# A change to a kernel

A Trainium2 kernel in raw Bass. Each change is traced through the code before it is run; then its result is given, and at the end why.

## The inputs

From the reference program:

~~~python
D_MODEL = 1024
BATCH = 1
SEQ = 256
DEPTH = 2
CTX_LEN = 256
GRID_W = 64
Q_BLOCK = 128
ROPE_THETA = 10000.0
EPS = 1e-6
MLA_HEADS = 6
MLA_Q_RANK = 256
MLA_KV_RANK = 128
MLA_NOPE = 64
MLA_ROPE = 32
MLA_V = 64
MLA_WIDTH = MLA_HEADS * MLA_V
GQA_HEADS = 6
GQA_KV_HEADS = 2
GQA_HEAD_DIM = 64
GQA_WIDTH = GQA_HEADS * GQA_HEAD_DIM
CONV_CH = 256
CONV_K = 31
MIX_WIDTH = MLA_WIDTH + GQA_WIDTH + CONV_CH
L_MLA_KV = 0
L_MLA_KR = L_MLA_KV + MLA_KV_RANK
L_GQA_K = L_MLA_KR + MLA_ROPE
L_GQA_V = L_GQA_K + GQA_KV_HEADS * GQA_HEAD_DIM
KV_COLS = L_GQA_V + GQA_KV_HEADS * GQA_HEAD_DIM
OFF_MLA_Q = 0
OFF_KV = OFF_MLA_Q + MLA_Q_RANK
OFF_GQA_Q = OFF_KV + KV_COLS
OFF_CONV = OFF_GQA_Q + GQA_WIDTH
OFF_GATE = OFF_CONV + 2 * CONV_CH
IN_COLS = OFF_GATE + MIX_WIDTH
N_MIXERS = 3
DA_HEADS = 8
DA_HEAD_DIM = 64
DA_V_DIM = 2 * DA_HEAD_DIM
ROPE_F = DA_HEAD_DIM // 4
FN_GROUPS = 8
FN_GROUP_DIM = D_MODEL // FN_GROUPS
HY_ORDER = 2
HY_EMB = 33
HY_BANDS = (HY_EMB - 1) // 2
def setup_inputs(seed=0):
    out = dict(first_inputs(seed))
    for name, value in second_inputs(seed + 1).items():
        if name != "x":
            out[name + "_2"] = value
    return out
def setup_inputs(seed=0):
    import zlib
    import numpy as np
    out = dict(_drawn_inputs(seed))
    spreads = {}
    factors = {'ctx': 3.001,
     'norm_w': 5.288,
     'b_mod': 4.539,
     'mla_q_norm': 7.526,
     'mla_kv_norm': 8.0,
     'gqa_q_norm': 8.0,
     'gqa_k_norm': 8.0,
     'conv_dw_b': 8.0,
     'conv_ln_w': 8.0,
     'conv_ln_b': 8.0,
     'conv_pw_b': 8.0,
     'norm1_g_2': 8.0,
     'norm2_g_2': 3.69,
     'attn_lq1_2': 5.543,
     'attn_lk1_2': 8.0,
     'attn_subln_g_2': 8.0,
     'fnet_b_o_2': 7.095,
     'final_g_2': 2.839}
    for name, (base, spread) in spreads.items():
        noise = np.random.default_rng([zlib.crc32(name.encode()), seed]).standard_normal(out[name].shape)
        drawn = base * np.exp(spread * noise) if base else spread * noise
        out[name] = __import__('jax').numpy.asarray(drawn.astype(out[name].dtype))
    for name, factor in factors.items():
        out[name] = (out[name] * factor).astype(out[name].dtype)
    return out
~~~

## The kernel

This version passes the check below. Parts that the changes do not touch are left out, as marked.

~~~python
from contextlib import ExitStack
import math
import numpy as np
import concourse.bass as bass
from concourse import mybir
F32 = mybir.dt.float32
F32R = mybir.dt.float32r
I32 = mybir.dt.int32
U32 = mybir.dt.uint32
ALU = mybir.AluOpType
ACT = mybir.ActivationFunctionType
AX_X = mybir.AxisListType.X
P = 128
D = 1024
KT = D // P
LAT = 256
TOK = 512
# ... lines 18 to 29 left out
D_FF = 3584
FF_TILES = D_FF // P
# ... lines 32 to 36 left out
SLOT = 4096
RING = 4
MOE_RING = 7
HALF = SLOT // 2
HI_RING = 3
DVE_SHARE = 1664
FF_CHUNKS = D_FF // 512
R_NORM, R_N1, R_N2, R_FB, R_FINAL, R_FINAL2, R_C, R_BMOD, R_ADA, R_ALL = 0, 2, 4, 6, 7, 8, 9, 13, 19, 31
S_MQ, S_MKV, S_GQ, S_GK, S_DWB, S_LNW, S_LNB, S_PWB, S_SUB, S_ALL = 0, 4, 6, 8, 10, 14, 18, 22, 26, 27
# ... lines 46 to 48 left out
def constant_table():
# ... lines 50 to 79 left out
    norm = 1.0 / math.sqrt(LAT * P)
# ... lines 81 to 91 left out
class Turns:
    def __init__(self):
        self.g = 0
    def next(self):
        b, n = self.g % 8, self.g // 8
        self.g += 1
        return b, n
# ... lines 99 to 127 left out
def build(nc, a, table, out, dumps=None):
    chunks = weight_chunks(a)
    index = {}
    for i, (name, _) in enumerate(chunks):
        index.setdefault(name, []).append(i)
    landed_at, total = [], [0] * RING
    for i, (_, parts) in enumerate(chunks):
# ... lines 135 to 137 left out
    with ExitStack() as ctx:
        def sb(name, shape, dt=F32):
            return ctx.enter_context(nc.sbuf_tensor(name, shape, dt))
        def sem(name):
            return ctx.enter_context(nc.semaphore(name))
        S_SCRATCH = 21400
        with ExitStack() as under:
            ring, H, modrow, scratch = [under.enter_context(nc.sbuf_tensor(name, shape, F32)) for name, shape in (
                ("ring", [P, RING * SLOT]), ("H", [P, KT, TOK]), ("modrow", [P, 2, 512]), ("scratch", [P, S_SCRATCH]))]
        ring_r, H_r, modrow_r, scratch_r = [sb(name, shape, F32R) for name, shape in (
# ... lines 148 to 153 left out
        mod = [sb(f"mod{m}", [P, (24, 24, 48, 48)[m], 2]) for m in range(4)]
# ... lines 155 to 167 left out
        def view(off, *shape, memory=scratch):
            n = int(np.prod(shape))
            assert off + n <= S_SCRATCH, (off, shape)
            v = memory[:, off:off + n]
            if len(shape) == 2:
                return v.rearrange("p (a b) -> p a b", a=shape[0])
            if len(shape) == 3:
                return v.rearrange("p (a b c) -> p a b c", a=shape[0], b=shape[1])
            return v
        xin = view(0, 4, D)
        rows = view(4096, D)
# ... lines 179 to 195 left out
        KR = view(18552, TOK)
        SIG = view(19064, TOK)
        ROTS = view(19576, TOK)
        XIN2 = view(3072, 2, D)
        Q2 = view(0, DA_HEADS, TOK)
        K2 = view(4096, DA_HEADS, TOK)
        V2 = view(8192, 4, D)
        PR2 = view(12288, 2, 2, TOK)
        PT2 = view(14336, 4, LAT)
# ... lines 205 to 210 stand in the diff
        HE = view(M0 + 2048, KT, SLOTS, memory=scratch_r)
        HE_LO = modrow_r[:, :, :]
        PICK = view(M0 + 3072, 2, 2, P)
        PGT = view(M0 + 3584, LAT)
        SIL = cond[:, :, :, :].rearrange("p a b c -> p (a b c)")
        HIDDEN = view(M0 + 3840, 512)
        HT = view(M0 + 4352, 2, 4, SLOTS, memory=scratch_r)
        HT_LO = view(M0 + 5376, 2, 4, SLOTS, memory=scratch_r)
# ... lines 219 to 240 left out
        bank = [ctx.enter_context(nc.psum_tensor(f"bank{b}", [P, 512], F32)) for b in range(8)]
# ... lines 242 to 248 left out
        bank_ready = [sem(f"bank_ready{b}") for b in range(8)]
        bank_taken = [sem(f"bank_taken{b}") for b in range(8)]
        pass_ready = [sem(f"pass_ready{b}") for b in range(8)]
        pass_taken = [sem(f"pass_taken{b}") for b in range(8)]
        weights_landed = [sem(f"weights_landed{s}") for s in range(MOE_RING)]
        weights_used = [sem(f"weights_used{s}") for s in range(MOE_RING)]
# ... lines 255 to 262 left out
        pool_chain = sem("pool_chain")
        cond_ready = sem("cond_ready")
        squares_ready = sem("squares_ready")
        seed_ready = sem("seed_ready")
# ... lines 267 to 272 stand in the diff
        prob_ready = sem("prob_ready")
        conv0_ready = sem("conv0_ready")
        conv1_ready = sem("conv1_ready")
        conv_sq = sem("conv_sq")
# ... lines 277 to 284 left out
        hi_ready = sem("hi_ready")
        lo_ready = sem("lo_ready")
        lo_rest_ready = sem("lo_rest_ready")
        hi_used = sem("hi_used")
        tokens_hi_ready = sem("tokens_hi_ready")
        hidden_hi_ready = sem("hidden_hi_ready")
# ... lines 291 to 300 left out
        def attention_steps(units, fill):
# ... lines 302 to 315 left out
            yield "mod second", fill[-1]
        def unit1(l, u):
            per = 4 if l == 0 else 2
            stream = u % per // 2
            return u // per, stream, u % 2, (TOK, LAT)[stream]
        def norm_params(i):
            return [(TOK, 0, 1, 0, R_NORM), (TOK, 1, 1, 0, R_NORM + 1), (LAT, None, None, None, R_FINAL),
                    (TOK, 2, 1, 0, R_N1), (LAT, 2, 4, 3, R_N2), (LAT, 3, 1, 0, R_N1 + 1),
                    (LAT, 3, 4, 3, R_N2 + 1), (LAT, None, None, None, R_FINAL2)][i]
        def squares(i):
            return view(10752 if i < 5 else 12288, KT, TOK)
        def layer_specs(l):
            nq = queries(l)
            return [([SQ[:, 0, 0:nq], SQ[:, 1, 0:nq]], 1, 1, nq), ([SQ[:, 2, :]], 2, 1, TOK),
                    ([SQ[:, 3, :]], 3, 2, TOK)] + [([SQ[:, 4 + j, 0:nq]], 3, 2, nq) for j in range(3)]
        def conv_specs(l):
            return [([PR[:, 0, c, 0:queries(l)] for c in range(2)], 1, 1, queries(l))]
        DA_SPECS = [([Q2[:, h, 0:LAT]], 2, 1, LAT) for h in range(DA_HEADS)]
        def spec_columns(specs):
            at, c = [], 0
            for _, _, nb, n in specs:
# ... lines 337 to 339 left out
        def moe_order():
            order = []
            for i in range(FF_CHUNKS):
                order.append(("w1", i))
                order.append(("w3", i))
                if i:
                    order.append(("w2", i - 1))
            return order + [("w2", FF_CHUNKS - 1)]
        def moe_source(kind, e, i):
            w = a[f"moe_{kind}_2"][0]
            if kind == "w2":
                return w[bass.ds(e, 1), 512 * i:512 * i + 512, :].rearrange("e (k p) n -> p (e k) n", p=P)
            return w[bass.ds(e, 1), :, 512 * i:512 * i + 512].rearrange("e (k p) n -> p (e k) n", p=P)
        def moe_slot(s, kind):
            v = ring[:, s * SLOT:(s + 1) * SLOT] if s < RING else scratch[:, (s - RING) * SLOT:(s - RING + 1) * SLOT]
# ... lines 355 to 360 stand in the diff
            s, off = h // 2 % MOE_RING, h % 2 * HALF
            memory, s = (in_ring, s) if s < RING else (in_scratch, s - RING)
            return memory[:, s * SLOT + off:s * SLOT + off + HALF]
        def raw_half(h):
            return half_slot(h, ring, scratch)
        def low_half(h):
            return half_slot(h, ring_r, scratch_r)
# ... lines 368 to 411 left out
        def _(sp):
            sp.dma_start(xin[:, 0:2, :], a["x"][0].rearrange("(t p) d -> p t d", p=P)).then_inc(x_landed, 16)
            sp.dma_start(xin[:, 2:4, :], a["ctx"][0].rearrange("(t p) d -> p t d", p=P)).then_inc(x_landed, 16)
            for i, (_, parts) in enumerate(chunks):
                s = i % RING
                if i >= RING:
                    sp.wait_ge(weights_used[s], i // RING)
                for src, width, off in parts:
                    k = src.shape[1]
                    dst = ring[:, s * SLOT + off:s * SLOT + off + k * width].rearrange("p (k n) -> p k n", k=k)
                    sp.dma_start(dst, src).then_inc(weights_landed[s], 16)
            def pass_loads(e, it):
                for c, (kind, i) in enumerate(moe_order()):
                    s = c % MOE_RING
                    sp.wait_ge(weights_used[s], it * 3 + (used_base[s] + c // MOE_RING))
                    sp.dma_start(moe_slot(s, kind), moe_source(kind, e, i)).then_inc(weights_landed[s], 16)
# ... lines 428 to 438 left out
        def _(pool):
# ... lines 440 to 445 left out
            for l in range(2):
# ... lines 447 to 453 left out
                product = H[:, 6, 0:queries(l)].rearrange("p (s t) -> p s t", s=ns)
                for i in range(CONV_K):
                    src = UP[:, 0, 0:ns, i:i + LAT]
                    tap = taps[:, 0, CONV_K * l + i:CONV_K * l + i + 1]
                    if i == 0:
                        link(nc.gpsimd.tensor_scalar(acc, src, tap, svec[:, S_DWB + 2 * l:S_DWB + 2 * l + 1],
                                                     ALU.mult, ALU.add))
                        continue
                    link(nc.gpsimd.tensor_scalar(product, src, tap, None, ALU.mult))
                    last = nc.gpsimd.tensor_tensor(acc, acc, product, ALU.add)
                    if i < CONV_K - 1:
                        link(last)
                    else:
                        last.then_inc(conv0_ready, 1)
            pool.wait_ge(list_ready, 1)
# ... lines 469 to 475 stand in the diff
        @block.tensor
        def _(pe):
            t = Turns()
            taken_chunks = [0]
            release = []
            counts = {"h": 0, "squares": 0, "roots": 0}
            def product(out_, w, x_, first, last):
                m = nc.tensor.matmul(out_, w, x_, start=first, stop=last)
# ... lines 484 to 489 stand in the diff
                    pe.wait_ge(bank_taken[b], n)
                return b, n
            def group(parts, out_of):
                b, _ = start()
                for i, (w, x_) in enumerate(parts):
                    m = product(out_of(bank[b]), w, x_, i == 0, i == len(parts) - 1)
                m.then_inc(bank_ready[b], 1)
            def chunk(name, k=KT, width=512, off=0):
                i = taken_chunks[0]
                assert chunks[i][0] == name, (chunks[i][0], name)
                taken_chunks[0] += 1
                pe.wait_ge(weights_landed[i % RING], landed_at[i])
                s0 = (i % RING) * SLOT
                return i % RING, ring[:, s0:s0 + k * width].rearrange("p (k n) -> p k n", k=k)
            def transposes(parts):
                b, _ = start()
                for dst, src, n in parts(bank[b]):
                    m = nc.tensor.transpose(dst, src, ident[0:n, 0:n])
                m.then_inc(bank_ready[b], 1)
            def mod_first(m, c):
                s, w = chunk(f"mod{m}.{c}")
                b, _ = start()
# ... lines 512 to 515 left out
                last.then_inc(bank_ready[b], 1)
# ... lines 517 to 519 left out
            def mod_pair(what, mc):
# ... lines 521 to 525 left out
                else:
                    rb, rn = row_turn[mc]
                    b, _ = start()
# ... lines 529 to 532 left out
                    last.then_inc(bank_ready[b], 1)
            def norm(i):
                n_tok, m = norm_params(i)[:2]
                banks = [start()[0] for _ in range(n_tok // P)]
                for k in range(KT):
                    counts["squares"] += 1
                    pe.wait_ge(squares_ready, counts["squares"])
                    for tt, b in enumerate(banks):
                        last = product(bank[b][:, 0:1], squares(i)[:, k, P * tt:P * tt + P],
                                       tab[:, T_RED:T_RED + 1], k == 0, k == KT - 1)
                        if k == KT - 1:
                            last.then_inc(bank_ready[b], 1)
                spread_roots([(None, 0, 1, n_tok)])
            def spread_roots(specs):
                counts["roots"] += 1
                pe.wait_ge(root_ready, counts["roots"])
                for c0, (_, _, nb, n) in zip(spec_columns(specs)[0], specs):
                    b, _ = start()
# ... lines 551 to 556 left out
                    last.then_inc(bank_ready[b], 1)
            def sums_of_squares(specs):
                b, _ = start()
# ... lines 560 to 564 left out
                last.then_inc(bank_ready[b], 1)
            def h_tiles():
                counts["h"] += KT
                pe.wait_ge(h_ready, counts["h"])
            def columns(w, c0, width, rhs, out_of=None):
                group([(w[:, k, c0:c0 + width], rhs(k)) for k in range(w.shape[1])],
                      out_of or (lambda bk: bk[0:width, 0:rhs(0).shape[-1]]))
            def layer1(l):
# ... lines 573 to 586 left out
                b, _ = start()
# ... lines 588 to 591 left out
                last.then_inc(bank_ready[b], 1)
# ... lines 593 to 648 left out
                for what, u in attention_steps((24, 12)[l], FILL[l]):
# ... lines 650 to 654 left out
                    pair, stream, qt, keys = unit1(l, u)
                    q0, k0 = LAT * stream + P * qt, TOK - keys
                    if what == "scores":
                        for i in range(2):
                            b, _ = start()
# ... lines 660 to 667 left out
                            m.then_inc(bank_ready[b], 1)
                    else:
# ... lines 670 to 676 left out
                        if qt == 1:
                            b, _ = start()
# ... lines 679 to 691 left out
                            last.then_inc(bank_ready[b], 1)
# ... lines 693 to 762 left out
            for what, u in attention_steps(2 * DA_HEADS, FILL[2]):
                if what.startswith("mod"):
                    mod_pair(what, u)
                elif what == "scores":
                    h, qt = u // 2, u % 2
                    for i in range(2):
                        b, _ = start()
                        r = slice(64 * i, 64 * i + 64)
                        product(bank[b][:, :], Q2[r, h, P * qt:P * qt + P], K2[r, h, :], True, True)\
                            .then_inc(bank_ready[b], 1)
                elif what == "values":
# ... lines 774 to 778 left out
                    if qt == 1:
                        b, _ = start()
# ... lines 781 to 783 left out
                        last.then_inc(bank_ready[b], 1)
# ... lines 785 to 790 left out
            for c in range(2):
                s, w = chunk(f"wo{c}")
                for j in range(4):
                    columns(w, P * j, P, lambda k: H[:, k, 0:LAT])
# ... lines 795 to 814 stand in the diff
            for g in range(KT):
                f_turns.append((t.g % 8, t.g // 8))
                b, _ = start()
                for tt in range(2):
                    last = product(bank[b][:, LAT * tt:LAT * tt + LAT], H[:, g, P * tt:P * tt + P],
                                   tab[:, T_DFT:T_DFT + 2 * P], True, True)
                last.then_inc(bank_ready[b], 1)
# ... lines 822 to 847 left out
            b, _ = start()
            nc.tensor.matmul(bank[b][0:1, 0:OVER], tab[0:EXPERTS, T_PART:T_PART + 1], SELR[0:EXPERTS, :],
                             start=True, stop=True)
            nc.tensor.matmul(bank[b][0:1, 3:4], tab[0:EXPERTS, T_ONES:T_ONES + 1], OVR[0:EXPERTS, :],
                             start=True, stop=True).then_inc(bank_ready[b], 1)
            for i in range(4):
                tt, half = i // 2, i % 2
# ... lines 855 to 860 left out
            for _ in range(HI_RING):
                pe.sem_inc(hi_used, 1)
            assert not release
            pe.wait_ge(list_ready, 1)
            passes = pe.value_load(LIST[0:1, 11:12], min_val=EXPERTS, max_val=EXPERTS + OVER)
            with pe.Fori(0, passes) as j:
                halves = iter(half_chunks())
# ... lines 868 to 881 stand in the diff
                        for k in range(4):
                            kk = 4 * half + k
                            last = split_product(bank[b][:, :], [x_[:, kk, :] for x_ in (HE, HE_LO)],
                                                 [x_[:, k, :] for x_ in w], kk == 0, kk == KT - 1)
                        release.append(hi_used)
                    release.append(weights_used[at[kind, i] % MOE_RING])
                    last.then_inc(pass_ready[b], 1)
                at = {c: n_ for n_, c in enumerate(moe_order())}
                pe.wait_ge(pick_ready, j + 1)
                for half in range(2):
                    pe.wait_ge(pass_taken[5 + half], j * 2 + 1)
# ... lines 893 to 897 left out
                    last.then_inc(pass_ready[5 + half], 1)
# ... lines 899 to 904 left out
                for i in range(FF_CHUNKS + 1):
# ... lines 906 to 917 left out
                    if i:
# ... lines 919 to 922 left out
                        for wh in range(2):
                            w = split_half("w2", i - 1)
                            for q in range(2):
                                qq = 2 * wh + q
                                for half in range(2):
# ... lines 928 to 932 left out
                                    if i == FF_CHUNKS and qq == 3:
                                        last.then_inc(pass_ready[3 + half], 1)
# ... lines 935 to 938 left out
                for n, (b, per, use) in enumerate(((5, 2, 2), (6, 2, 2), (7, 2, 2), (2, 8, 8))):
                    pe.wait_ge(pass_taken[b], j * per + use)
                    for kk in range(2):
                        f = P * (2 * n + kk)
                        last = product(bank[b][:, LAT * kk:LAT * kk + LAT], YS[:, f:f + P], PGT, True, True)
                        if release and kk == 0:
                            last.then_inc(release.pop(0), 1)
# ... lines 946 to 949 left out
            for i in range(4):
                tt, half = i // 2, i % 2
# ... lines 952 to 959 left out
        def _(act):
# ... lines 961 to 970 left out
            def take(func, dst, src, b, n, **kw):
                act.wait_ge(bank_ready[b], n + 1)
                nc.scalar.activation(dst, src, func, **kw).then_inc(bank_taken[b], 1)
            def copy_and_square(dst, dsq, src, b, n):
                act.wait_ge(bank_ready[b], n + 1)
# ... lines 976 to 987 left out
            def norm(i, written):
                n_tok, m, _, shift, _ = norm_params(i)
                for k in range(KT):
                    if written:
                        act.wait_ge(bank_taken[written[k][0]], written[k][1] + 1)
                    nc.scalar.activation(squares(i)[:, k, 0:n_tok], X[:, k, 0:n_tok], ACT.Square).then_inc(squares_ready, 1)
                t.skip(n_tok // P)
                seed(n_tok // P)
                rb, rn = t.next()
                if m is None:
                    return
                for k in range(KT):
                    if k < KT - 1:
                        counts["scaled"] += 1
# ... lines 1002 to 1013 stand in the diff
                    b, n = t.next()
                    copy_and_square(dst, SQ[:, j, 0:w], bank[b][:, 0:w], b, n)
                b, n = t.next()
                take(ACT.Copy, KR[64:96, :], bank[b][64:96, :], b, n)
                b, n = t.next()
                copy_and_square(KG[:, 0, :], SQ[:, 3, :], bank[b][:, :], b, n)
                b, n = t.next()
                take(ACT.Copy, VG, bank[b][:, :].rearrange("p (t d) -> p t d", t=4), b, n)
# ... lines 1022 to 1044 left out
                def exps(u, turns):
                    _, _, _, keys = unit1(l, u)
                    act.wait_ge(max_ready, 24 * l + u + 1)
                    for i, (b, n) in enumerate(turns):
                        nc.scalar.activation(PR[:, u % 2, i, 0:keys], bank[b][:, 0:keys], ACT.Exp,
                                             scale=QK ** -0.5 if unit1(l, u)[0] < 3 else GQA_D ** -0.5,
                                             bias=nbias[:, u % 2, i:i + 1], accum_out=rsum[:, u % 2, i:i + 1])\
                            .then_inc(bank_taken[b], 1)
                for what, u in attention_steps((24, 12)[l], FILL[l]):
# ... lines 1054 to 1058 left out
                    pair, stream, qt, keys = unit1(l, u)
                    if what == "scores":
                        waiting.append((u, [t.next(), t.next()]))
# ... lines 1062 to 1082 left out
                for c in range(2):
                    last = nc.scalar.activation(CONV[:, c, 0:nq], CONV[:, c, 0:nq], ACT.Silu,
                                                bias=svec[:, S_LNB + 2 * l + c:S_LNB + 2 * l + c + 1])
# ... lines 1086 to 1093 left out
            for s in range(2):
                nc.scalar.activation(cond[:, s, :, 0:2], vec[:, :, R_C + 2 * s:R_C + 2 * s + 2],
                                     ACT.Silu).then_inc(cond_ready, 1)
# ... lines 1097 to 1104 left out
            act.wait_ge(bank_ready[x[0][0]], x[0][1] + 1)
# ... lines 1106 to 1123 left out
            def exps2(u, turns):
                act.wait_ge(max_ready, 36 + u + 1)
                for i, (b, n) in enumerate(turns):
                    nc.scalar.activation(PR2[:, u % 2, i, :], bank[b][:, :], ACT.Exp, scale=GQA_D ** -0.5,
                                         bias=nbias[:, u % 2, i:i + 1], accum_out=rsum[:, u % 2, i:i + 1])\
                        .then_inc(bank_taken[b], 1)
            for what, u in attention_steps(2 * DA_HEADS, FILL[2]):
                if what.startswith("mod"):
                    mod_step(what, u)
                elif what == "scores":
                    waiting.append((u, [t.next(), t.next()]))
                    if u < 2:
                        exps2(*waiting.pop())
                elif what == "values":
                    h, qt = u // 2, u % 2
                    b, n = t.next()
                    take(ACT.Copy, PT2[:, :, P * qt:P * qt + P],
                         bank[b][:, :].rearrange("p (k q) -> p k q", k=4), b, n)
                    if qt == 1:
                        ob, on = t.next()
                    if waiting:
                        exps2(*waiting.pop())
                    if qt == 1:
                        copy_and_square(H[:, h, 0:LAT], Q2[:, h, 0:LAT], bank[ob][:, 0:LAT], ob, on)
# ... lines 1148 to 1162 stand in the diff
                    take(ACT.Copy, FG[:, g, :, :], bank[b][:, :].rearrange("p (t d) -> p t d", t=2), b, n)
            for g in range(KT):
                b, n = t.next()
                if g % 2 == 0:
                    take(ACT.Copy, H[:, g, 0:LAT], bank[b][:, 0:LAT], b, n)
            norm(6, x_tiles())
# ... lines 1169 to 1172 left out
            for i in range(4):
                b, n = t.next()
                take(ACT.Copy, H2T[:, i // 2, 512 * (i % 2):512 * (i % 2) + 512], bank[b][:, :], b, n)
            act.wait_ge(list_ready, 1)
            passes = act.value_load(LIST[0:1, 11:12], min_val=EXPERTS, max_val=EXPERTS + OVER)
            with act.Fori(0, passes) as j:
                for what, i in moe_events():
                    if what == "split":
# ... lines 1181 to 1187 stand in the diff
                        for half in range(2):
                            act.wait_ge(pass_ready[5 + half], j * 2 + 1)
                            nc.scalar.activation(HE[:, 4 * half:4 * half + 4, :],
                                                 bank[5 + half][:, :].rearrange("p (k s) -> p k s", k=4),
                                                 ACT.Copy).then_inc(tokens_hi_ready, 1)
                    elif what == "silu":
                        act.wait_ge(pass_ready[0], j * 7 + (i + 1))
                        act.wait_ge(pass_taken[1], j * 7 + (i + 1))
                        nc.scalar.activation(SIL, bank[0][:, :], ACT.Silu).then_inc(pass_taken[0], 1)
                    elif what == "hidden":
                        act.wait_ge(pass_ready[2], j * 8 + (i + 1))
                        nc.scalar.activation(HT[:, i % 2, :, :],
                                             bank[2][:, :].rearrange("p (k s) -> p k s", k=4),
                                             ACT.Copy).then_inc(hidden_hi_ready, 1)
                act.wait_ge(pass_ready[3], j + 1)
                nc.scalar.activation(YS[:, 0:512], bank[3][:, :], ACT.Copy).then_inc(pass_taken[3], 1)
# ... lines 1204 to 1215 left out
        def _(dve):
# ... lines 1217 to 1225 left out
            def ready():
                b, n = t.next()
                dve.wait_ge(bank_ready[b], n + 1)
                return b, n
# ... lines 1230 to 1233 left out
            def mod_step(what, mc):
# ... lines 1235 to 1239 left out
                part, k0 = c // 2, 4 * (c % 2)
                r = R_BMOD + 3 * m + part if m < 2 else R_ADA + 6 * (m - 2) + part
                v.tensor_tensor(mod[m][:, 4 * c:4 * c + 4, :], bank[b][:, 0:8].rearrange("p (k s) -> p k s", k=4),
                                bcast(vec[:, k0:k0 + 4, r], [P, 4, 2], 2), ALU.add).then_inc(bank_taken[b], 1)
# ... lines 1244 to 1250 left out
            def newton(columns):
# ... lines 1252 to 1257 left out
                v.tensor_tensor(r, y, p_, ALU.mult).then_inc(root_ready, 1)
            def norm(i, x_written):
                n_tok, m, scale, _, r = norm_params(i)
                if m is not None:
                    written(*mod_last[m])
                    for s, _, _ in streams(n_tok):
                        last = v.scalar_tensor_tensor(scale_col[:, :, s], mod[m][:, KT * scale:KT * scale + KT, s], 1.0,
                                                      vec[:, :, r], ALU.add, ALU.mult)
                    link(last)
                squares_in(n_tok // P, 1)
                newton(n_tok // P)
                rb, _ = ready()
                rs = bank[rb]
                for k in range(KT):
                    if x_written:
                        written(*x_written[k])
                    for s, t0, t1 in streams(n_tok):
                        col = vec[:, k, r:r + 1] if m is None else scale_col[:, k, s:s + 1]
                        dst = X if i == 2 else H
                        last = v.scalar_tensor_tensor(dst[:, k, t0:t1], X[:, k, t0:t1], col, rs[:, t0:t1],
                                                      ALU.mult, ALU.mult)
                    if k == KT - 1:
                        last.then_inc(bank_taken[rb], 1)
                    elif m is not None:
# ... lines 1282 to 1290 stand in the diff
                    for s, t0, t1 in streams(n_tok):
                        last = v.scalar_tensor_tensor(X[:, k, t0:t1], bank[b][:, t0:t1],
                                                      mod[m][:, KT * part + k, s:s + 1], X[:, k, t0:t1],
                                                      ALU.mult, ALU.add)
# ... lines 1295 to 1300 stand in the diff
                counts["rope"] += 1
                v.tensor_tensor(tmp_, rotated, s_, ALU.mult).then_inc(bank_taken[b], 1)
                link(v.tensor_tensor(x_, x_, c_, ALU.mult))
                return v.tensor_tensor(x_, x_, tmp_, ALU.add)
            def row_max(u, turns, keys, scale):
                for i, (b, n) in enumerate(turns):
                    dve.wait_ge(bank_ready[b], n + 1)
                    last = v.tensor_reduce(nmax[:, u % 2, i:i + 1], bank[b][:, 0:keys], AX_X, ALU.max, negate=True)
                link(last)
                v.tensor_scalar(nbias[:, u % 2, :], nmax[:, u % 2, :], scale, None, ALU.mult).then_inc(max_ready, 1)
            def layer1(l, x_written):
# ... lines 1312 to 1325 left out
                columns = spec_columns(layer_specs(l))[1]
# ... lines 1327 to 1335 left out
                for x_, r, w in [(CKV, S_MKV, TOK), (KG[:, 0, :], S_GK, TOK)] \
                        + [(QG[:, j, 0:nq], S_GQ, nq) for j in range(3)]:
                    b, n = ready()
                    v.scalar_tensor_tensor(x_, x_, svec[:, r + l:r + l + 1], bank[b][:, 0:w],
                                           ALU.mult, ALU.mult).then_inc(bank_taken[b], 1)
# ... lines 1341 to 1378 left out
                for what, u in attention_steps(units, FILL[l]):
# ... lines 1380 to 1382 left out
                    pair, stream, qt, keys = unit1(l, u)
# ... lines 1384 to 1394 left out
                    else:
# ... lines 1396 to 1400 left out
                        if qt == 1:
                            b, n = ready()
                            t0 = LAT * stream
                            v.tensor_tensor(H[:, pair, t0:t0 + LAT], bank[b][:, 0:LAT], GATE[:, pair, t0:t0 + LAT],
                                            ALU.mult).then_inc(bank_taken[b], 1)
# ... lines 1406 to 1418 left out
                columns = spec_columns(conv_specs(l))[1]
                squares_in(columns, columns)
                newton(columns)
                rb, _ = ready()
# ... lines 1423 to 1427 left out
                for c in range(2):
                    b, n = ready()
                    v.scalar_tensor_tensor(H[:, 6 + c, 0:nq], bank[b][:, 0:nq],
                                           svec[:, S_PWB + 2 * l + c:S_PWB + 2 * l + c + 1], GATE[:, 6 + c, 0:nq],
                                           ALU.add, ALU.mult).then_inc(bank_taken[b], 1)
# ... lines 1433 to 1435 left out
            v.tensor_tensor(lprod[:, :], lqk[:, 0:4:2], lqk[:, 1:4:2], ALU.mult).then_inc(lam_in, 1)
# ... lines 1437 to 1460 left out
            for k in range(KT):
                b, n = ready()
                v.tensor_copy(X[:, k, LAT:TOK], bank[b][:, 0:LAT]).then_inc(bank_taken[b], 1)
# ... lines 1464 to 1481 left out
            for what, u in attention_steps(2 * DA_HEADS, FILL[2]):
# ... lines 1483 to 1487 left out
                elif what == "scale":
# ... lines 1489 to 1494 left out
                    v.scalar_tensor_tensor(PR2[:, s, 0, :], PR2[:, s, 0, :], rinv[:, s, 0:1], PR2[:, s, 1, :],
                                           ALU.mult, ALU.add).then_inc(prob_ready, 1)
                else:
                    t.skip(1 + u % 2)
            columns = spec_columns(DA_SPECS)[1]
            squares_in(columns, columns)
            newton(columns)
            for h in range(DA_HEADS):
                b, n = ready()
# ... lines 1504 to 1516 stand in the diff
            link(v.tensor_tensor(scale_col[:, :, 1], mod[3][:, 2 * KT:3 * KT, 0], vec[:, :, R_FB], ALU.mult))
            for k in range(KT):
                last = v.tensor_scalar(X[:, k, 0:LAT], X[:, k, 0:LAT], scale_col[:, k, 1:2], None, ALU.add)
            link(last)
            for g in range(KT):
                if g % 2:
                    b, n = ready()
# ... lines 1524 to 1527 left out
            for g in range(KT):
                if g % 2:
                    b, n = ready()
                    v.tensor_copy(H[:, g, 0:LAT], bank[b][:, 0:LAT]).then_inc(bank_taken[b], 1)
# ... lines 1532 to 1542 left out
            v.tensor_tensor(DIF, MX[:, :, 1], MX[:, :, 0], ALU.subtract).then_inc(diff_ready, 1)
# ... lines 1544 to 1550 left out
            v.tensor_tensor(MASK, OH1, OH2, ALU.add).then_inc(mask_ready, 1)
# ... lines 1552 to 1574 left out
            v.tensor_scalar(SELR[0:EXPERTS, :], iota[0:EXPERTS, 0:OVER], RNK[0:EXPERTS, :], OVR[0:EXPERTS, :],
                            ALU.is_equal, ALU.mult).then_inc(sel_ready, 1)
# ... lines 1577 to 1588 left out
            with dve.Fori(0, passes) as j:
                e = dve.value_load(LIST[0:1, bass.ds(j, 1)], min_val=0, max_val=EXPERTS - 1)
                off = dve.value_load(LIST[0:1, bass.ds(j + 16, 1)], min_val=0, max_val=SLOTS)
                for tt in range(2):
                    col = POSM[:, tt, bass.ds(e, 1)]
                    v.tensor_scalar(PICK[:, 0, tt, :], tab[:, bass.ds(off + T_IOTA, P)], col, None, ALU.is_equal)
                    last = v.tensor_scalar(PICK[:, 1, tt, :], tab[:, bass.ds(off + T_IOTA, P)], col,
                                           GW[:, tt, bass.ds(e, 1)], ALU.is_equal, ALU.mult)
# ... lines 1597 to 1603 stand in the diff
                    elif what == "tokens":
                        for half in range(2):
                            dve.wait_ge(tokens_hi_ready, j * 2 + (half + 1))
                            ks = slice(4 * half, 4 * half + 4)
                            v.tensor_tensor(HE_LO[:, ks, :],
                                            bank[5 + half][:, :].rearrange("p (k s) -> p k s", k=4),
                                            HE[:, ks, :].bitcast(F32), ALU.subtract).then_inc(pass_taken[5 + half], 1)
                        dve.wait_ge(pass_ready[7], j * 2 + 1)
                        v.tensor_copy(PGT, bank[7][:, 0:LAT]).then_inc(pass_taken[7], 1)
                    elif what == "multiply":
                        dve.wait_ge(pass_ready[1], j * 7 + (i + 1))
# ... lines 1615 to 1621 stand in the diff
                dve.wait_ge(pass_ready[4], j + 1)
                v.tensor_copy(YS[:, 512:1024], bank[4][:, :]).then_inc(pass_taken[4], 1)
                dve.wait_ge(pass_taken[2], j * 8 + 1)
                for n_, (b, per, use) in enumerate(((5, 2, 2), (6, 2, 2), (7, 2, 2), (2, 8, 8))):
                    dve.wait_ge(pass_ready[b], j * per + use)
                    for kk in range(2):
                        k = 2 * n_ + kk
                        last = v.scalar_tensor_tensor(X[:, k, 0:LAT], bank[b][:, LAT * kk:LAT * kk + LAT],
# ... lines 1630 to 1663 left out
~~~

## The check

Each version is built for the chip and then run in the instruction-level simulator with its race detector on. The run must end, and the outputs must be finite and agree with the reference within bounds. A version can fail by a data race, a semaphore race, a deadlock, NaN or inf, wrong values, a read of memory that it has not written, or a refusal by the build. The simulator fills memory that was never written with NaN and refuses most reads of bytes that still belong to an earlier tile. The race detector takes semaphore waits and drains, with what follows from them, as order. Queue order serves between TensorE's matmuls and transposes, except in the row-tile case below; on another engine it does not order a compute instruction's write after an earlier compute instruction's read, whatever the distance. It also counts as data races, when nothing orders them, two engines on one PSUM bank and 32-partition quadrant, reads included; two matmuls from different row tiles of one tiling mode into one bank and quadrant; and two Pool instructions in which different Q7 cores both read or both write the same 16 partitions, the cores being counted from each operand's start partition. A wait on an engine's compute instruction covers its earlier compute instructions. Most reads of SBUF or PSUM bytes last written under another tensor's name are refused, padding included.

## Change 1, to the kernel above

~~~diff
--- before.py
+++ after.py
@@ -205,6 +205,11 @@
         ROTS2 = view(15872, TOK)
         HID = view(0, FF_TILES, LAT)
         SI2 = view(FF_TILES * LAT, 2, LAT)
+        HID_HI = view(FF_TILES * LAT + 2 * LAT, FF_TILES, LAT, memory=scratch_r)
+        HID_LO = view(0, FF_TILES, LAT, memory=scratch_r)
+        FF_PARTS = (2 * FF_TILES + 2) * LAT
+        HN_LO = H_r[:, :].rearrange("p (k t) -> p k t", k=KT)[:, :, 0:LAT]
+        HN_HI = H_r[:, :].rearrange("p (k t) -> p k t", k=KT)[:, :, LAT:TOK]
         FG = view(12288, KT, 2, LAT)
         M0 = (MOE_RING - RING) * SLOT
         H2T = view(M0, 2, D)
@@ -267,6 +272,8 @@
         root_ready = sem("root_ready")
         scaled_ready = sem("scaled_ready")
         h_ready = sem("h_ready")
+        h_hi_ready = sem("h_hi_ready")
+        hidden_lo_ready = sem("hidden_lo_ready")
         rope_ready = sem("rope_ready")
         keys_ready = sem("keys_ready")
         max_ready = sem("max_ready")
@@ -355,6 +362,19 @@
             return v.rearrange("p (k n) -> p k n", k=4 if kind == "w2" else KT)
         def half_chunks():
             return [(2 * c + half, c, kind, i, half) for c, (kind, i) in enumerate(moe_order()) for half in range(2)]
+        FF_HALVES = [(f"{w}.{c}", half) for c in range(FF_CHUNKS) for half in range(2) for w in ("w1", "w3")]
+        FF_HALVES += [(f"w2.{m}", half) for m in range(KT) for half in range(2)]
+        def ff_half(n, memory):
+            name, half = FF_HALVES[n]
+            s0 = index[name][0] % RING * SLOT
+            if name.startswith("w2"):
+                rows = FF_TILES // 2
+                return memory[:, s0 + rows * P * half:s0 + rows * P * (half + 1)].rearrange("p (k n) -> p k n", k=rows)
+            return memory[:, s0:s0 + SLOT].rearrange("p (k n) -> p k n", k=KT)[:, :, 2 * P * half:2 * P * half + 2 * P]
+        def ff_high(n):
+            rows, width = (FF_TILES // 2, P) if FF_HALVES[n][0].startswith("w2") else (KT, 2 * P)
+            return view(FF_PARTS + n % HI_RING * HALF, rows, width, memory=scratch_r)
+        SPLIT_BEFORE = len(FF_HALVES)
         HALVES = 2 * len(moe_order())
         assert HALVES % HI_RING == 0 and len(moe_order()) % MOE_RING == 0
         def half_slot(h, in_ring, in_scratch):
@@ -469,7 +489,7 @@
             passes = pool.value_load(LIST[0:1, 11:12], min_val=EXPERTS, max_val=EXPERTS + OVER)
             with pool.Fori(0, passes) as j:
                 for h in range(HALVES):
-                    pool.wait_ge(hi_ready, j * HALVES + (h + 1))
+                    pool.wait_ge(hi_ready, j * HALVES + (SPLIT_BEFORE + h + 1))
                     own = slice(DVE_SHARE, HALF)
                     nc.gpsimd.tensor_tensor(low_half(h)[:, own], raw_half(h)[:, own],
                                             HI_PARTS[h % HI_RING][:, own].bitcast(F32), ALU.subtract).then_inc(lo_rest_ready, 1)
@@ -484,6 +504,10 @@
                 if release and not last:
                     m.then_inc(release.pop(0), 1)
                 return m
+            def split_product(out_, w, x_, first, last):
+                product(out_, w[0], x_[0], first, False)
+                product(out_, w[0], x_[1], False, False)
+                return product(out_, w[1], x_[0], False, last)
             def start():
                 b, n = t.next()
                 if n:
@@ -795,20 +819,31 @@
                 release.append(weights_used[s])
             norm(4)
             h_tiles()
-            for c in range(FF_CHUNKS):
-                s1, w1 = chunk(f"w1.{c}")
-                s3, w3 = chunk(f"w3.{c}")
-                for j in range(4):
-                    columns(w1, P * j, P, lambda k: H[:, k, 0:LAT])
-                    columns(w3, P * j, P, lambda k: H[:, k, 0:LAT])
-                release += [weights_used[s1], weights_used[s3]]
-            g = t.g - 1
-            for m in range(KT):
-                s, w = chunk(f"w2.{m}", k=FF_TILES, width=P)
-                if m == 0:
-                    pe.wait_ge(bank_taken[g % 8], g // 8 + 1)
-                columns(w, 0, P, lambda k: HID[:, k, :])
-                release.append(weights_used[s])
+            for n, (name, half) in enumerate(FF_HALVES):
+                pe.wait_ge(lo_ready, n + 1)
+                hi, lo = ff_high(n), ff_half(n, ring_r)
+                if name.startswith("w2"):
+                    if name == "w2.0" and half == 0:
+                        pe.wait_ge(hidden_lo_ready, FF_TILES)
+                    if half == 0:
+                        b, _ = start()
+                    for k in range(FF_TILES // 2):
+                        kk = FF_TILES // 2 * half + k
+                        last = split_product(bank[b][:, 0:LAT], (hi[:, k, :], lo[:, k, :]),
+                                             (HID_HI[:, kk, :], HID_LO[:, kk, :]), kk == 0, kk == FF_TILES - 1)
+                    if half:
+                        last.then_inc(bank_ready[b], 1)
+                else:
+                    for j in range(2):
+                        b, _ = start()
+                        for k in range(KT):
+                            last = split_product(bank[b][:, 0:LAT], [x_[:, k, P * j:P * j + P] for x_ in (hi, lo)],
+                                                 (HN_HI[:, k, :], HN_LO[:, k, :]), k == 0, k == KT - 1)
+                        last.then_inc(bank_ready[b], 1)
+                release.append(hi_used)
+                if half:
+                    release.append(weights_used[index[name][0] % RING])
+            taken_chunks[0] += 2 * FF_CHUNKS + KT
             norm(5)
             h_tiles()
             f_turns = []
@@ -868,14 +903,10 @@
                 def split_half(kind_, i_):
                     h, _, kind, i, _ = next(halves)
                     assert (kind, i) == (kind_, i_)
-                    pe.wait_ge(lo_ready, j * HALVES + (h + 1))
+                    pe.wait_ge(lo_ready, j * HALVES + (SPLIT_BEFORE + h + 1))
                     pe.wait_ge(lo_rest_ready, j * HALVES + (h + 1))
                     k = 2 if kind == "w2" else 4
                     return [x_.rearrange("p (k n) -> p k n", k=k) for x_ in (HI_PARTS[h % HI_RING], low_half(h))]
-                def split_product(out_, w, x_, first, last):
-                    product(out_, w[0], x_[0], first, False)
-                    product(out_, w[0], x_[1], False, False)
-                    return product(out_, w[1], x_[0], False, last)
                 def up(b, kind, i):
                     for half in range(2):
                         w = split_half(kind, i)
@@ -1002,12 +1033,26 @@
                         act.wait_ge(scaled_ready, counts["scaled"])
                     else:
                         act.wait_ge(bank_taken[rb], rn + 1)
+                    if i == 4:
+                        nc.scalar.activation(HN_HI[:, k, :], H[:, k, 0:LAT], ACT.Identity,
+                                             bias=mod[m][:, shift * KT + k, 0:1]).then_inc(h_hi_ready, 1)
+                        continue
                     for s, t0, t1 in streams(n_tok):
                         last = nc.scalar.activation(H[:, k, t0:t1], H[:, k, t0:t1], ACT.Identity,
                                                     bias=mod[m][:, shift * KT + k, s:s + 1])
                     last.then_inc(h_ready, 1)
             def x_tiles():
                 return [t.next() for _ in range(KT)]
+            def ff_split(n):
+                i = index[FF_HALVES[n][0]][0]
+                act.wait_ge(weights_landed[i % RING], landed_at[i])
+                if n >= HI_RING:
+                    act.wait_ge(hi_used, n - HI_RING + 1)
+                nc.scalar.activation(ff_high(n), ff_half(n, ring), ACT.Copy).then_inc(hi_ready, 1)
+            def hidden_high(pair):
+                if pair >= 0:
+                    for i in range(2 * pair, 2 * pair + 2):
+                        nc.scalar.activation(HID_HI[:, i, :], HID[:, i, :], ACT.Copy).then_inc(hidden_hi_ready, 1)
             def layer1(l):
                 nq = queries(l)
                 for dst, j, w in ((CQ[:, 0, 0:nq], 0, nq), (CQ[:, 1, 0:nq], 1, nq), (CKV, 2, TOK)):
@@ -1148,15 +1193,30 @@
             t.skip(1)
             seed(spec_columns(DA_SPECS)[1])
             t.skip(DA_HEADS)
-            norm(4, x_tiles())
-            used = []
-            for i in range(FF_TILES):
-                b, n = t.next()
-                if i >= 2:
-                    act.wait_ge(bank_taken[used[i - 2][0]], used[i - 2][1] + 1)
-                take(ACT.Silu, SI2[:, i % 2, :], bank[b][:, 0:LAT], b, n)
-                used.append(t.next())
-            norm(5, x_tiles())
+            x = x_tiles()
+            for n in range(2):
+                ff_split(n)
+            norm(4, x)
+            ff_split(2)
+            used, ff_x = [], []
+            for n, (name, half) in enumerate(FF_HALVES):
+                if name.startswith("w1"):
+                    for j in range(2):
+                        b, bn = t.next()
+                        if len(used) > j:
+                            act.wait_ge(bank_taken[used[j][0]], used[j][1] + 1)
+                        take(ACT.Silu, SI2[:, j, :], bank[b][:, 0:LAT], b, bn)
+                    hidden_high(n // 2 - 1)
+                elif name.startswith("w3"):
+                    used = [t.next(), t.next()]
+                    if n // 2 == 2 * FF_CHUNKS - 1:
+                        act.wait_ge(bank_taken[used[1][0]], used[1][1] + 1)
+                        hidden_high(n // 2)
+                elif half:
+                    ff_x.append(t.next())
+                if n + HI_RING < len(FF_HALVES):
+                    ff_split(n + HI_RING)
+            norm(5, ff_x)
             for g in range(KT):
                 b, n = t.next()
                 if g % 2 == 0:
@@ -1181,7 +1241,7 @@
                         if i % 2 == 0:
                             s, turn = i // 2 % MOE_RING, i // 2 // MOE_RING
                             act.wait_ge(weights_landed[s], j * 48 + (landed_base[s] + 16 * (turn + 1)))
-                        act.wait_ge(hi_used, j * HALVES + (i + 1))
+                        act.wait_ge(hi_used, j * HALVES + (SPLIT_BEFORE + i + 1))
                         nc.scalar.activation(HI_PARTS[i % HI_RING], raw_half(i), ACT.Copy)\
                             .then_inc(hi_ready, 1)
                     elif what == "tokens":
@@ -1282,9 +1342,15 @@
                         last.then_inc(scaled_ready, 1)
                     elif i == 7:
                         last.then_inc(final_scaled, 1)
-            def residual(m, part, n_tok, x_written):
+                if i == 4:
+                    for k in range(KT):
+                        dve.wait_ge(h_hi_ready, k + 1)
+                        v.scalar_tensor_tensor(HN_LO[:, k, :], H[:, k, 0:LAT], mod[m][:, 3 * KT + k, 0:1],
+                                               HN_HI[:, k, :].bitcast(F32), ALU.add, ALU.subtract).then_inc(h_ready, 1)
+            def residual(m, part, n_tok, x_written, before=lambda k: None):
                 turns = []
                 for k in range(KT):
+                    before(k)
                     b, n = ready()
                     if x_written:
                         written(*x_written[k])
@@ -1295,6 +1361,17 @@
                     last.then_inc(bank_taken[b], 1)
                     turns.append((b, n))
                 return turns
+            def ff_low(n):
+                if n < len(FF_HALVES):
+                    dve.wait_ge(hi_ready, n + 1)
+                    v.tensor_tensor(ff_half(n, ring_r), ff_half(n, ring), ff_high(n).bitcast(F32), ALU.subtract)\
+                        .then_inc(lo_ready, 1)
+            def hidden_low(pair):
+                if pair >= 0:
+                    for i in range(2 * pair, 2 * pair + 2):
+                        dve.wait_ge(hidden_hi_ready, i + 1)
+                        v.tensor_tensor(HID_LO[:, i, :], HID[:, i, :], HID_HI[:, i, :].bitcast(F32), ALU.subtract)\
+                            .then_inc(hidden_lo_ready, 1)
             def rotate(x_, rotated, c_, s_, tmp_, b):
                 if counts["rope"]:
                     dve.wait_ge(rope_ready, counts["rope"])
@@ -1504,13 +1581,29 @@
                 v.scalar_tensor_tensor(H[:, h, 0:LAT], H[:, h, 0:LAT], subg[:, 0:1], bank[b][:, 0:LAT],
                                        ALU.mult, ALU.mult).then_inc(bank_taken[b], 1)
             x = residual(2, 2, LAT, x)
+            for n in range(2):
+                ff_low(n)
             norm(4, x)
-            for i in range(FF_TILES):
-                sb_, sn = t.next()
-                b, n = ready()
-                dve.wait_ge(bank_taken[sb_], sn + 1)
-                v.tensor_tensor(HID[:, i, :], SI2[:, i % 2, :], bank[b][:, 0:LAT], ALU.mult).then_inc(bank_taken[b], 1)
-            x = residual(2, 5, LAT, x)
+            ff_low(2)
+            ups = [n for n, (name, _) in enumerate(FF_HALVES) if not name.startswith("w2")]
+            for n in ups:
+                if n % 2 == 0:
+                    silu_turns = [t.next(), t.next()]
+                    hidden_low(n // 2 - 1)
+                else:
+                    for j in range(2):
+                        b, bn = ready()
+                        dve.wait_ge(bank_taken[silu_turns[j][0]], silu_turns[j][1] + 1)
+                        v.tensor_tensor(HID[:, n - 1 + j, :], SI2[:, j, :], bank[b][:, 0:LAT], ALU.mult)\
+                            .then_inc(bank_taken[b], 1)
+                    if n == ups[-1]:
+                        hidden_low(n // 2)
+                ff_low(n + HI_RING)
+            def down_lows(k):
+                if k:
+                    ff_low(len(ups) + 2 * k + HI_RING - 1)
+                ff_low(len(ups) + 2 * k + HI_RING)
+            x = residual(2, 5, LAT, x, before=down_lows)
             for s in range(RING, MOE_RING):
                 dve.sem_inc(weights_used[s], 1)
             norm(5, x)
@@ -1597,7 +1690,7 @@
                 last.then_inc(pick_ready, 1)
                 for what, i in moe_events():
                     if what == "split":
-                        dve.wait_ge(hi_ready, j * HALVES + (i + 1))
+                        dve.wait_ge(hi_ready, j * HALVES + (SPLIT_BEFORE + i + 1))
                         own = slice(0, DVE_SHARE)
                         v.tensor_tensor(low_half(i)[:, own], raw_half(i)[:, own],
                                         HI_PARTS[i % HI_RING][:, own].bitcast(F32), ALU.subtract).then_inc(lo_ready, 1)
@@ -1615,7 +1708,7 @@
                         dve.wait_ge(pass_taken[0], j * 7 + (i + 2))
                         v.tensor_tensor(HIDDEN, SIL, bank[1][:, :], ALU.mult).then_inc(pass_taken[1], 1)
                     elif what == "hidden":
-                        dve.wait_ge(hidden_hi_ready, j * 7 + (i + 1))
+                        dve.wait_ge(hidden_hi_ready, j * 7 + (FF_TILES + i + 1))
                         v.tensor_tensor(HT_LO[:, i % 2, :, :],
                                         bank[2][:, :].rearrange("p (k s) -> p k s", k=4),
                                         HT[:, i % 2, :, :].bitcast(F32), ALU.subtract).then_inc(pass_taken[2], 1)
~~~

### Trace

1. Hunks in order.
 - Views: HID_HI, HID_LO in scratch_r, with the offset FF_PARTS; HN_LO, HN_HI in H_r.
 - Semaphores: h_hi_ready and hidden_lo_ready are added.
 - FF_HALVES, ff_half, ff_high and SPLIT_BEFORE are added.
 - Pool: the hi_ready wait is offset by SPLIT_BEFORE.
 - PE: split_product moves to the outer scope. The FFN becomes a walk over halves, with lo_ready waits and hi_used/weights_used releases. The MoE lo_ready wait is offset.
 - ACT: norm(4) writes HN_HI. ff_split and hidden_high are added, the FFN loop is rewritten, and the MoE hi_used wait is offset.
 - DVE: norm(4) writes HN_LO. residual gains `before`; ff_low, hidden_low and down_lows are added; MoE waits are offset by SPLIT_BEFORE and FF_TILES.

2. Sizes. FF_TILES = 28, FF_CHUNKS = 7. HID is columns 0..7168, SI2 7168..7680, HID_HI 7680..14848, HID_LO 0..7168. FF_PARTS = 58*256 = 14848, and three slots of 2048 end at 20992, below S_SCRATCH = 21400. A w2 half is 14*128 = 1792 columns, within a slot. FF_HALVES holds 28 + 16 = 44 entries.

3. First trips: can the split start? ACT runs ff_split(0) and ff_split(1) before norm(4), filling 14848..16896 and 16896..18944. squares(4) is 10752..14848, so it touches neither. DVE runs ff_low(0) and ff_low(1) after the residual, and its norm comes after that. ACT issues the splits after x_tiles() without waiting on the norm, so DVE's hi_ready waits of 1 and 2 are met once w1.0 and w3.0 land. PT2 (14336..15360) is read by PE value products whose output ACT has already taken through bank_ready. The remaining layouts of that phase are not traced here.

4. norm(4). DVE scales H[:, k, 0:LAT]; ACT waits scaled_ready (or bank_taken[rb] for k = 7) and writes HN_HI in H_r columns LAT:TOK of each k. DVE waits h_hi_ready k+1, reads H, and overwrites the same elements as HN_LO. Its increment makes h_ready rise by KT = 8, which is what h_tiles expects. PE reads both parts under H_r, the name that wrote them. H_r's declaration is left out.

5. Middle trip, n = 4 (w1.1 is index 4? The order per chunk is w1.c half 0, w3.c half 0, w1.c half 1, w3.c half 1, so n = 4 is w1.1 half 0). ACT takes two silu banks after waiting for bank_taken of `used`, then hidden_high(1) copies HID tiles 2 and 3. DVE wrote those at n = 3, in the order j = 0, 1. ACT has waited on the j = 1 product through `used[1]`, and a wait on an engine's compute instruction covers its earlier compute instructions. DVE's hidden_low(1) waits hidden_hi_ready 4 before overwriting HID with HID_LO. No gap.

6. Does the three-slot ring block? ff_split(n+3) waits hi_used n+1. The release for half n rides on a matmul of half n+1, which needs only lo_ready n+2 and free banks. At n = 0, ff_split(3) waits hi_used 1, carried by half 1, whose low part was made before norm(4). DVE reaches ff_low(3) before the w3 products, and PE can produce half 1 without them. The cycle stays open.

7. MoE counts. After the FFN hi_ready and lo_ready stand at 44, hidden_hi_ready at 28, and hi_used at 44, plus 3 from pe.sem_inc. The offsets SPLIT_BEFORE = 44 and FF_TILES = 28 match.

8. HID_HI against squares(4). Tiles 12 and up lie in 10752..14848. ACT writes them only after norm(4)'s banks and roots are through, thus after PE read the squares. That direction is ordered.

9. HID_HI against squares(5). `return view(10752 if i < 5 else 12288, KT, TOK)` is unchanged, so squares(5)[:, 0, 0:256] is columns 12288..12544. HID_HI tile 18 begins at 7680 + 18*256 = 12288: the same bytes. k = 1 lands on 12800, tile 20; k = 2 on tile 22; k = 3 on tile 24; k = 4 on tile 26. Previously HID and SI2 ended at 7680, so the squares of norm 5 met no FFN operand.

10. Who orders the Square after PE's last reads? PE reads HID_HI tiles 14..27 in every odd w2 half: n = 29, 31, ... 41, 43. On ACT the last synchronised work in the loop is at n = 40, ff_split(43), which waits `hi_used, n - HI_RING + 1` = 41. That proves half 40 finished. Trips 41, 42 and 43 only call t.next(). Then `norm(5, ff_x)` at k = 0 waits bank_taken of ff_x[0], the residual of w2.0, and writes 12288..12544. PE's halves 41 and 43 read tile 18 and are not covered by either wait.

11. Could another edge close it? For k = 0 to 4 the waits are for the residuals of w2.0 to w2.4, all earlier than w2.7. Half 43 itself waits lo_ready 44, which depends on ff_split(43). ACT issues the Square straight after that split, so half 43 tends to read after the overwrite. ff_split(43)'s weights_landed wait concerns only the DMA of w2.7. Nothing orders Square k = 0 against the reads by halves 41 and 43.

12. Slot overlap for k = 5: 14848..15104 is ff_high slot 0, last used by n = 42 (w2.7 half 0). The wait is for w2.5's residual, so this also lacks order. k = 6 (15360) and k = 7 (15872) share the slot; only k = 7 waits for w2.7's residual, which covers everything.

13. Weighing. The missing order in steps 10 and 12 is structural. A misread could also show as bytes last written under scratch and read as scratch_r, or as wrong values, but both follow from the unordered pair. The race detector should report ACT's Square against PE's HID_HI read. Nothing earlier in the printed code fails. The forecast is a data race on scratch columns 12288 onward.

Verdict before the run: it fails with a data race (chance of passing: 4 in 100).

### Result

The version failed with a data race.

~~~text
RaceCondition: Single-core race (core 0)
WRITE(scratch) without proper synchronization with prior op READ(scratch_r) which is PE instruction #4119, but this WRITE is only synchronized with PE instructions through #4105.
Prior Instruction I-6008 :  PE Matmult out=[dt.float32@bank3_set:[[512, 128], [1, 256]]] in=[dt.float32r@scratch_r_set+12288:[[21400, 128], [1, 256]], dt.float32r@ring_r_set+2304:[[16384, 128], [1, 128]]] start_tensor_calc=False stop_tensor_calc=False tile_size=(128, 128) tile_position=(0, 0) 
Current Instruction I-8421 : ACT Activation wait:S[bank_taken5]>=72 out=[dt.float32@scratch_set+12288:[[21400, 128], [1, 256]]] in=[dt.float32@X_set:[[4096, 128], [1, 256]], 0, 1, 0] func=ActivationFunctionType.Square  update:S[squares_ready]++1
~~~

## Trying a fix

Step 10 found it: the Square into scratch+12288 waits only bank_taken5 >= 72, the residual of w2.0. PE #4119 reads HID_HI tile 18 (ring column 2304 = 18*128) into bank3, thus w2.6, half 41. The Squares need w2.7's bank_ready.

~~~diff
--- before.py
+++ after.py
@@ -1217,4 +1217,5 @@
                 if n + HI_RING < len(FF_HALVES):
                     ff_split(n + HI_RING)
+            act.wait_ge(bank_ready[ff_x[-1][0]], ff_x[-1][1] + 1)
             norm(5, ff_x)
             for g in range(KT):
~~~

The last matmul of w2.7 raises this count, so the wait covers every PE read of HID_HI and of the ff_high slots, including step 12's k = 5 and k = 6. DVE's reads follow through lo_ready and hidden_lo_ready. ACT has already issued ff_split(43), the last thing half 43 needs from it, so no cycle forms. The remaining risk is a later fault in the left-out MoE lines, under the offset counts, that the stop concealed. Chance of passing: 85 in 100.

The patched version passed the check.

The pass confirms that the new wait orders the Squares after PE's reads, step 12's pair at `ff_high` slot 0 included; on a chip the patched version was not run. It cures the fault: Square k = 0 overwrites tile 18, which half 43 still reads, so no wait for an earlier half would do. Given up is only the overlap of Squares k = 0 to 6 with w2.7, and of k = 0 to 5 with what is left of w2.6's half 41. The later MoE fault that the try named as a risk did not appear.

## Why change 1 failed

The rule comes from the check: on different engines, a write after a read needs a semaphore path from the last reader. A wait for one group's result proves nothing about later groups that read the same operand. Before the change, no FFN operand shared bytes with squares(5). A chip can be harmed: the Trainium skill's "Trainium Architecture — The Big Picture" calls unsynced concurrent access to the same memory a real hazard. Half 43 could multiply squares in place of hidden values (not run).

The trace in hindsight. The forecast was right. Steps 9 to 11 decided it. Three slips did not matter. Step 5 has `hidden_low(1)` wait `hidden_hi_ready` 4 before it overwrites HID; it overwrites tile 2 at count 3, after that tile's own copy, and only tile 3 at count 4. Step 10 says "Trips 41, 42 and 43 only call t.next()", but trip 42 has half = 0 and calls nothing. Step 6 says that half n+1 "needs only lo_ready n+2 and free banks"; half 28, the first of w2.0, also waits `hidden_lo_ready` 28. That blocks nothing: ACT issues `hidden_high(13)` before `ff_split(30)`, and DVE `hidden_low(13)` before `ff_low(30)`. Step 12's second overlap remains in the patched version, ordered by the same wait. Step 4 rests partly on a left-out line, in the declaration of H_r. The pass of the patched version settles in the simulator the doubts about names, ring progress and the MoE counts.

To carry over. When new operands enlarge a phase's share of a scratch buffer, compare their column ranges with what later phases write, and check that the waits there cover the last reader on each engine, not merely the first result.
